# A change to a kernel

A Trainium2 kernel in raw Bass. Each change is traced through the code before it is run; then its result is given, and at the end why.

## The inputs

From the reference program:

~~~python
D_MODEL = 1024
BATCH = 1
SEQ = 512
DEPTH = 1
MEM_LEN = 256
MLA_HEADS = 8
QK_NOPE = 64
QK_ROPE = 32
V_HEAD = 64
Q_LORA = 256
KV_LORA = 256
ROPE_THETA = 10000.0
Q_BLOCK = 128
S5_GROUP_CH = 16
S5_WIDTH = 512
S5_GROUPS = S5_WIDTH // S5_GROUP_CH
S5_STATE = 64
DT_MIN = 1e-3
DT_MAX = 1e-1
XATTN_HEADS = 4
XATTN_HEAD_DIM = 128
N_EXPERTS = 64
TOP_K = 8
N_EXPERT_GROUPS = 8
TOPK_GROUPS = 4
EXPERT_FF = 256
SHARED_FF = 256
ROUTED_SCALE = 2.5
MOE_BLOCK = 128
LN_EPS = 1e-5
RMS_EPS = 1e-6
DEEPNORM_ALPHA = (2.0 * DEPTH) ** 0.25
DEEPNORM_BETA = (8.0 * DEPTH) ** -0.25
IN_SIZES = (Q_LORA, KV_LORA, QK_ROPE, S5_WIDTH, D_MODEL, D_MODEL)
IN_WIDTH = sum(IN_SIZES)
IN_OFFSETS = tuple(int(v) for v in np.cumsum(IN_SIZES)[:-1])
_first_inputs = first_inputs
_narrow_inputs = first_inputs
D_MIX = D_MODEL
D_A = D_MIX // 2
D_B = D_MIX - D_A
HEAD_DIM = 64
H_A = D_A // HEAD_DIM
H_B = D_B // HEAD_DIM
N_KV = 2
GQA = H_B // N_KV
D_KV = N_KV * HEAD_DIM
CHUNK = 128
N_GATES = 3
def setup_inputs(seed=0):
    out = dict(first_inputs(seed))
    for name, value in second_inputs(seed + 1).items():
        if name != "x":
            out[name + "_2"] = value
    return out
def setup_inputs(seed=0):
    import zlib
    import numpy as np
    out = dict(_drawn_inputs(seed))
    spreads = {}
    factors = {}
    for name, (base, spread) in spreads.items():
        noise = np.random.default_rng([zlib.crc32(name.encode()), seed]).standard_normal(out[name].shape)
        drawn = base * np.exp(spread * noise) if base else spread * noise
        out[name] = __import__('jax').numpy.asarray(drawn.astype(out[name].dtype))
    for name, factor in factors.items():
        out[name] = (out[name] * factor).astype(out[name].dtype)
    return out
~~~

## The kernel

This version passes the check below. Parts that the changes do not touch are left out, as marked.

~~~python
from contextlib import ExitStack
import numpy as np
import concourse.bass as bass
from concourse import mybir
F32 = mybir.dt.float32
I32 = mybir.dt.int32
U32 = mybir.dt.uint32
ALU = mybir.AluOpType
ACT = mybir.ActivationFunctionType
AX = mybir.AxisListType.X
P = 128
T = 512
NT = T // P
D = 1024
KD = D // P
NMEM = 256
H1, NOPE, ROPE = 8, 64, 32
# ... lines 18 to 72 left out
class Plan:
    def __init__(self, order, banks):
        self.n, self.read, self.by, self.where, self.before = {}, {}, {}, {}, {}
# ... lines 76 to 101 left out
        return [(w, i) for w, i, _ in self.order[:n - 1] if self.where[w, i] == bank][-1]
    def full(self, name, i):
# ... lines 104 to 111 stand in the diff
    def s5_in(i):
        add("s5r", i, "dve")
        add("s5i", i, "dve")
    def s5_out(i):
        if i % 4 == 3:
            add("s5y", i // 4, "dve")
    for i in range(4):
        add("u", i, "act")
    for t in range(NT):
        add("hqkv", t, "act")
        s5_in(t)
# ... lines 123 to 128 stand in the diff
        add("q", h, "dve")
        if h % 3 == 0:
            s5_in(4 + h // 3)
        if h % 3 == 1:
            s5_out(2 + h // 3)
    for c in range(4):
        add("kn", c, "act")
    s5_in(7)
# ... lines 137 to 163 stand in the diff
        add("mix", i, "dve")
    for h in range(XH):
# ... lines 166 to 258 left out
            add("fd", 2 * DOWN_PARTS.index(p) + t, "act" if p == "p1" else "dve")
    return o
# ... lines 261 to 276 stand in the diff
    p += [("mix", k, ("mix", 7)) for k in range(8)]
    p += [("kx", h, ("kx", h)) for h in range(4)]
# ... lines 279 to 299 left out
def host_stream(w):
# ... lines 301 to 323 left out
    krope = np.concatenate([kr, kr, ks, ks], 1)
    qh = []
    for h in range(H1):
# ... lines 327 to 329 left out
    ukv = w_ukv.reshape(256, H1, 128)
# ... lines 331 to 344 left out
    make = {
        "u": lambda i: a_panel(w_in, 544 + i * P), "hqkv": lambda i: two(w_in, i, 0),
        "krope": lambda i: a_panel(krope, 0), "q": lambda i: pair(qh, i, 4), "kn": lambda i: pair(kn, i, 4),
        "v": lambda i: two(vv, 0, 0), "gm": lambda i: a_panel(w_in, gmla0 + i * P),
        "ym": lambda i: pair(w["w_mla_o"][0], i, 2), "gs": lambda i: a_panel(w_in, gs50 + i * P),
# ... lines 350 to 444 left out
def build(nc, a, out, scratch):
    plan = Plan(psum_order(), 8)
    with ExitStack() as ctx:
# ... lines 448 to 452 left out
        def tile(name, i):
            return bank[plan.where[name, i]]
        slab1, slab2, slab3, slab4 = [sb(f"slab{i}", 4096) for i in range(1, 5)]
        slab6, slab7, slab8, slab9 = [sb(f"slab{i}", 2048) for i in range(6, 10)]
        work = sb("work", 6656)
        s5x = sb("s5x", 5120)
# ... lines 459 to 474 left out
        def fm(slab, k, at=0):
            return slab[:, at + k * T:at + (k + 1) * T]
# ... lines 477 to 485 left out
        xT = slab1
        qhat, khat = slab2, slab3
        hq = work[:, 0:2048].rearrange("p (t n) -> p t n", t=4)
        hT = work[:, 2048:4096]
        v_tok = slab6[:, :].rearrange("p (t n) -> p t n", t=4)
        oT = slab7
        rope_k, krope, krope_t = slab7[:, 0:512], slab7[:, 512:1024], slab7[:, 1024:1536]
        s5tmp = slab7[:, 1536:2048]
        uT = slab8
        yT = slab9
# ... lines 496 to 507 left out
        def probs(v, qt, w=None):
            w = (qt + 1) * P if w is None else w
            at = (v % 2) * 1280 + pofs[qt]
            return work[:, at:at + w]
        def probsT(v):
# ... lines 513 to 519 stand in the diff
        kxT = slab8[:, 0:1024].rearrange("p (h n) -> p h n", h=4)
        vx = slab8[:, 1024:2048].rearrange("p (t n) -> p t n", t=2)
        x1T, xqT, oxT, x2, x2T = slab1, slab7, slab9, slab4, slab2
# ... lines 523 to 530 left out
        def xprobs(h, qt):
            at = (h % 2) * 1280 + qt * 256
            return work[:, at:at + 256]
        rt_at = [0]
        def rt(n):
# ... lines 536 to 538 left out
            return work[:, at:at + n]
# ... lines 540 to 546 left out
        sd_w = work[:, 4608:6656]
# ... lines 548 to 559 left out
        gsilu = [slab9[0:CAP, 512 * b:512 * b + FF] for b in range(2)]
        hid = [slab9[0:CAP, 512 * b + FF:512 * b + 2 * FF] for b in range(2)]
        hidT = [slab9[:, 1024 + 256 * b:1024 + 256 * b + 2 * CAP] for b in range(2)]
        gu_w = [ring[:, 0:4096], ring[:, 4096:8192], slab1[:, :], slab2[:, :]]
        dn_w = [ring[:, 8192:10240], ring[:, 10240:12288], slab3[:, 0:2048], slab3[:, 2048:4096]]
        SLOT_HOME = {0: "work", 1: "ring_lo", 2: "ring_hi", 3: "slab1", 4: "work", 5: "slab2", 6: "slab1", 7: "ring_lo"}
        homes = {"work": work[:, 0:4096], "ring_lo": ring[:, 0:4096], "ring_hi": ring[:, 4096:8192], "slab1": slab1[:, :], "slab2": slab2[:, :]}
        yslot = {k: [homes[h][:, t * D:(t + 1) * D] for t in range(NT)] for k, h in SLOT_HOME.items()}
        nth_use = {k: sum(SLOT_HOME[j] == h for j in range(k + 1)) for k, h in SLOT_HOME.items()}
        diag = {5: [s5x[:, 2048 + t * P:2048 + (t + 1) * P] for t in range(NT)],
                4: [s5x[:, 2560 + t * P:2560 + (t + 1) * P] for t in range(NT)],
                7: [work[:, 4096 + t * P:4096 + (t + 1) * P] for t in range(NT)]}
# ... lines 572 to 576 left out
        wsT = work[:, 0:1024].rearrange("p (h n) -> p h n", h=8)
# ... lines 578 to 583 left out
        aT = slab9
# ... lines 585 to 590 left out
        bsq = slab9
# ... lines 592 to 596 left out
        def nsa_p(w, j, q, k0=0, k1=None):
            at = (w % 2) * 2560
            return work[:, at + tri_at(j, q, k0):at + tri_at(j, q, q + 1 if k1 is None else k1)]
# ... lines 600 to 608 left out
        tb1, tb2, tb3, tb4 = [blocks(work[:, 1024 * i:1024 * i + 1024]) for i in range(4)]
# ... lines 610 to 612 left out
        def kept(n, i):
            at = 4096 + 1024 * (n % 2) + 256 * i
            return work[:, at:at + 256]
# ... lines 616 to 621 left out
        UNITS = FT
        PART = {p: i for i, p in enumerate(("p1", "p2", "p5", "p6", "p7", "p3", "p4"))}
        READ = {p: i for i, p in enumerate(("p2", "p6", "p5 first", "p7", "p5", "p3", "p4"))}
# ... lines 625 to 638 left out
        xb, yb = g_blocks(xT, (0, 2048), 4), g_blocks(yT, (0, 1024), 2)
# ... lines 640 to 696 left out
        tiny = sm(8)
        psum_full = sem("psum_full")
        act_evac = sem("act_evac")
        dve_evac = sem("dve_evac")
# ... lines 701 to 712 left out
        merged_ready = sem("merged_ready")
# ... lines 714 to 739 left out
        sums_ready, t_ready, gate_ready, actf_ready = sem("sums_ready"), sem("t_ready"), sem("gate_ready"), sem("actf_ready")
# ... lines 741 to 757 left out
        def _(sp):
# ... lines 759 to 777 left out
            for j in range(2):
                sp.dma_start(xT[:, 2048 * j:2048 * (j + 1)], a["x_fm"][:, 2048 * j:2048 * (j + 1)]).then_inc(in_x[j], 16)
# ... lines 780 to 868 left out
        def _(pe):
            closed = [0]
            def free(name, i):
                key = plan.before[name, i]
                if key:
                    pe.wait_ge(act_evac if plan.by[key] == "act" else dve_evac, plan.done(*key))
# ... lines 875 to 878 left out
            def evac(name, i):
                pe.wait_ge(act_evac if plan.by[name, i] == "act" else dve_evac, plan.done(name, i))
            def need(what, i):
                n = panel_at[what, i]
                pe.wait_ge(landed[slot(n)], 16 * uses(n))
            def product(name, i, lhs, rhs, dst=None, new=True, last=True):
                if new:
                    free(name, i)
                dst = tile(name, i)[:, :] if dst is None else dst
                for k in range(len(lhs)):
                    mm = nc.tensor.matmul(dst, lhs[k], rhs[k], start=(k == 0), stop=(k == len(lhs) - 1))
                if last:
                    close(mm, name, i)
                return mm
# ... lines 893 to 897 left out
            def mcols(what, i, kn, at=0):
                p = panel(what, i)
                return [p[:, (at + k) * P:(at + k + 1) * P] for k in range(kn)]
            def s5_in(i):
                r = slice(32 * (i % 4), 32 * (i % 4) + 32)
                for name, m in (("s5r", b_re), ("s5i", b_im)):
                    product(name, i, [m[r, i // 4, :]], [fm(uT, i // 4)[r, :]])
            def s5_out(i):
                if i % 4 == 0:
                    free("s5y", i // 4)
                pe.wait_ge(s5_x, i + 1)
                r = slice(32 * (i % 4), 32 * (i % 4) + 32)
                dst = tile("s5y", i // 4)[r, :]
                nc.tensor.matmul(dst, c_re[:, i, :], s5xr[i % 2], start=True, stop=False)
                mm = nc.tensor.matmul(dst, c_im[:, i, :], s5xi[i % 2], start=False, stop=True)
                if i % 4 == 3:
                    close(mm, "s5y", i // 4)
                else:
                    mm.then_inc(s5_used, 1)
            def nsa_scores(w, m):
                i, br, q, j = w // 2, w % 2, m // 2, m % 2
                r = slice(64 * j, 64 * j + 64)
                product("s2", 8 * w + m, [fm(q2T, i)[r, q * P:(q + 1) * P]], [(ksT, kwT)[br][r, 0:(q + 1) * P]],
# ... lines 921 to 948 left out
            for i in range(4):
                need("u", i)
                free("u", i)
                w = mcols("u", i, KD)
                for k in range(KD):
                    if i == 0 and k % 4 == 0:
                        pe.wait_ge(in_x[k // 4], 16)
                    mm = nc.tensor.matmul(tile("u", i)[:, :], w[k], fm(xT, k), start=(k == 0), stop=(k == KD - 1))
                close(mm, "u", i)
            for t in range(NT):
                if t == 0:
                    for k in range(4):
                        need("hqkv", k)
                product("hqkv", t, [fm(xT, k)[:, t * P:(t + 1) * P] for k in range(KD)],
# ... lines 963 to 967 left out
                s5_in(t)
            s5_out(0)
# ... lines 970 to 975 stand in the diff
            for h in range(H1):
                if h == 0:
                    evac("hT", 1)
                if h % 4 == 0:
                    need("q", h // 4)
                product("q", h, mcols("q", h // 4, 2, 2 * (h % 4)), [fm(hT, k) for k in range(2)])
                if h % 3 == 0:
                    s5_in(4 + h // 3)
                if h % 3 == 1:
                    s5_out(2 + h // 3)
            need("kn", 0)
            evac("hT", 3)
            for c in range(4):
                product("kn", c, mcols("kn", 0, 2, 2 * c), [fm(hT, 2 + k) for k in range(2)])
            s5_in(7)
            s5_out(5)
            need("v", 0)
# ... lines 993 to 1002 stand in the diff
                    pe.wait_ge(khat_ready, h // 4 + 1)
                    for qt in range(NT):
# ... lines 1005 to 1010 left out
                if h >= 2:
# ... lines 1012 to 1017 left out
                    for k in range(NT):
# ... lines 1019 to 1043 stand in the diff
                    key = plan.last_before("memT" if n == 0 else "kc", i)
                    pe.wait_ge(act_evac if plan.by[key] == "act" else dve_evac, plan.done(*key))
# ... lines 1046 to 1070 left out
            for n in range(G_UNITS):
                q, kind = n // 3, n % 3
                if kind < 2:
                    for m in (2 * q, 2 * q + 1):
                        need(("gs", "glu")[kind], m)
# ... lines 1076 to 1080 left out
                    g_unit(n, 2, g_weights(n), lambda i: g_sums(n, i), yb, yt, 4)
                if n >= G_UNITS - 4:
# ... lines 1083 to 1089 stand in the diff
                    for k in range(KD):
                        need("mix", k)
                product("mix", i, [fm(merged, k)[:, t * P:(t + 1) * P] for k in range(KD)],
                        [panel("mix", k)[:, half * 512:half * 512 + 512] for k in range(KD)])
            for h in range(XH):
                need("kx", h)
                if h == 0:
                    evac("memT", 3)
                product("kx", h, mcols("kx", h, KD), [memT[:, k * 256:(k + 1) * 256] for k in range(KD)],
                        tile("kx", h)[:, 0:256])
            for t in range(2):
                if t == 0:
                    for k in range(4):
                        need("vx", k)
                product("vx", t, [memT[:, k * 256 + t * P:k * 256 + (t + 1) * P] for k in range(KD)],
# ... lines 1105 to 1108 left out
            for h in range(XH):
                need("xq", h)
# ... lines 1111 to 1113 left out
                product("xq", h, mcols("xq", h, KD), [fm(x1T, k) for k in range(KD)])
            for h in range(XH + 2):
                if h < XH:
                    evac("xq", h)
                    evac("kx", h)
                    for qt in range(NT):
                        product("xs", 4 * h + qt, [fm(xqT, h)[:, qt * P:(qt + 1) * P]], [kxT[:, h, :]],
                                tile("xs", 4 * h + qt)[:, 0:256])
                if h >= 2:
# ... lines 1123 to 1126 left out
                    product("xo", g, [vx[:, k, g * P:(g + 1) * P] for k in range(2)],
# ... lines 1128 to 1134 left out
            for i in range(8):
                t, half = i // 2, i % 2
                if i == 0:
                    for k in range(4):
                        need("xa", k)
                product("xa", i, [fm(oxT, k)[:, t * P:(t + 1) * P] for k in range(4)],
# ... lines 1141 to 1177 left out
            for c in range(2):
                for name in ("sg", "su"):
                    need(name, c)
                    free(name, c)
                    w = mcols(name, c, KD)
# ... lines 1183 to 1316 left out
            for i in range(8):
                t, half = i // 2, i % 2
                if i == 0:
                    for k in range(KD):
                        need("uv", k)
                if half == 0:
                    evac("hT2", 2 * t + 1)
                product("uv", i, [fm(h2T, k)[:, t * P:(t + 1) * P] for k in range(KD)],
# ... lines 1325 to 1327 left out
            for z, c in ((0, None), (None, 0), (1, None), (2, None), (None, 1)):
                if z is None:
                    need("kc", c)
                    product("kc", c, mcols("kc", c, KD), [fm(h2T, k) for k in range(KD)])
# ... lines 1332 to 1337 left out
            for t in range(NT):
                if t == 0:
                    for k in range(4):
                        need("vs", k)
                product("vs", t, [fm(h2T, k)[:, t * P:(t + 1) * P] for k in range(KD)],
# ... lines 1343 to 1345 left out
            for h in range(8):
                product("sv", h, [wsT[:, h, :]], [vg[:, :, 64 * h:64 * h + 64]],
                        tile("sv", h)[:, 0:256].rearrange("p (c d) -> p c d", c=4))
            evac("kc", 1)
            for what, name, x, j0 in (("w1k", "ck", kcA, 0), ("w1v", "ck", vcA, 2)):
                for k in range(4):
                    need(what, k)
# ... lines 1353 to 1386 left out
            for k in range(4):
                need("woa", k)
            evac("aT", 3)
            for i in range(8):
                t, half = i // 2, i % 2
                product("woa", i, [fm(aT, k)[:, t * P:(t + 1) * P] for k in range(4)],
                        [panel("woa", k)[:, half * 512:half * 512 + 512] for k in range(4)])
            for qt in range(NT):
# ... lines 1395 to 1401 stand in the diff
                nsa_scores(0, m)
            for w in range(NW + 2):
# ... lines 1404 to 1438 left out
            for i in range(8):
                t, half = i // 2, i % 2
                if i == 0:
                    for k in range(4):
                        need("wob", k)
                product("wob", i, [fm(bT, k)[:, t * P:(t + 1) * P] for k in range(4)],
# ... lines 1445 to 1485 left out
            for n in range(2):
                name = ("fg", "fu")[n]
                need(name, 0)
                need(name, 1)
# ... lines 1490 to 1505 left out
            for n in range(2, UNITS):
                name, j = ("fg", "fu")[n % 2], n // 2
                need(name, 2 * j)
                need(name, 2 * j + 1)
# ... lines 1510 to 1519 left out
            def plain_steps(k):
                need("fd", 2 * k)
# ... lines 1522 to 1550 left out
            for k in range(KH):
                for t in range(2):
                    down_step("p5", t, k, s1_at(k)[:, t * P:(t + 1) * P], t1_at(k))
                if k % 2 == 0:
                    need("fb", k // 2)
# ... lines 1556 to 1563 left out
        def _(act):
            def full(name, i):
                act.wait_ge(psum_full, plan.full(name, i))
            def copy(name, i, dst, src, scale=1.0):
                full(name, i)
                nc.scalar.activation(dst, src, ACT.Copy, scale=scale).then_inc(act_evac, 1)
# ... lines 1570 to 1575 left out
            def s5_tables(i):
                act.wait_ge(s5_frac, i + 1)
                if i >= 2:
                    act.wait_ge(s5_x, i - 1)
                c, s = s5cos[i % 2], s5sin[i % 2]
                nc.scalar.activation(c, s5f, ACT.Abs).then_inc(act_step, 1)
                astep[0] += 1
                nc.scalar.activation(s, s5f, ACT.Sin, scale=SIN_SCALE)
                act.wait_ge(act_step, astep[0])
                nc.scalar.activation(c, c, ACT.Sin, scale=-SIN_SCALE, bias=half_pi).then_inc(s5_tab, 1)
                if i + 1 < NST:
                    s5_rounds(i + 1)
            astep = [0]
            def exp(name, n, m, dst, width, freed):
# ... lines 1590 to 1592 left out
                nc.scalar.activation(dst, tile(name, n)[:, 0:width], ACT.Exp, bias=nmax[:, m % 4:m % 4 + 1],
                                     accum_out=rsum[:, m % 4:m % 4 + 1]).then_inc(act_evac, 1)
# ... lines 1595 to 1614 left out
            s5_tables(0)
            for i in range(4):
                copy("u", i, fm(uT, i), tile("u", i)[:, :])
            for t in range(NT):
                copy("hqkv", t, hq[:, t, :], tile("hqkv", t)[:, :])
                act.wait_ge(act_evac, plan.done("hqkv", t))
                for b in range(2):
                    nc.scalar.activation(fm(hT, 2 * (t % 2) + b)[:, 0:256], hq[:, t, 256 * b:256 * b + 256], ACT.Square,
                                         accum_out=sumsq[:, 2 * t + b:2 * t + b + 1]).then_inc(sumsq_ready, 1)
# ... lines 1624 to 1629 stand in the diff
            for i in range(4, 7):
                s5_tables(i)
            act.wait_ge(krope_ready, 1)
            for i in range(2):
                dst = khat[64:128, 4 * i * T:4 * (i + 1) * T].rearrange("p (h n) -> p h n", h=4)
                nc.scalar.activation(dst, krope[64:128, :].unsqueeze(1).broadcast_to([64, 4, T]), ACT.Copy).then_inc(khat_ready, 1)
            for c in range(4):
                full("kn", c)
                nc.scalar.activation(fm(khat, 2 * c)[0:64, :], tile("kn", c)[0:64, :], ACT.Copy)
                nc.scalar.activation(fm(khat, 2 * c + 1)[0:64, :], tile("kn", c)[64:128, :], ACT.Copy).then_inc(act_evac, 1)
# ... lines 1640 to 1650 stand in the diff
                            ("pt", 4 * (h - 2) + qt) if h >= 2 else None)
                if h >= 2:
# ... lines 1653 to 1658 stand in the diff
                        full("pt", 4 * g + qt)
                        if g >= 2:
                            full("o", g - 2)
                        nc.scalar.activation(probsT(g)[:, 0:qt + 1, qt * P:(qt + 1) * P],
                                             tile("pt", 4 * g + qt)[:, 0:(qt + 1) * P].rearrange("p (k n) -> p k n", n=P),
                                             ACT.Copy).then_inc(act_evac, 1)
# ... lines 1665 to 1682 stand in the diff
            for t in range(2):
                act.dma_start(memtok[t], a["mem"][t * P:(t + 1) * P, :]).then_inc(in_mem, 16)
# ... lines 1685 to 1688 left out
            for n in range(G_UNITS):
# ... lines 1690 to 1693 left out
                if n % 3 < 2:
                    act.wait_ge(unit_read, 7 * n + 7)
                    x = g_out(n)
                    nc.scalar.activation(x, x, ACT.Sigmoid).then_inc(gate_ready, 1)
                if n >= G_UNITS - 4:
# ... lines 1699 to 1704 left out
                    i.then_inc(act_evac, 1)
            for h in range(XH):
                copy("kx", h, kxT[:, h, :], tile("kx", h)[:, 0:256])
            for t in range(2):
                copy("vx", t, vx[:, t, :], tile("vx", t)[:, :])
            for c in range(1, KD, 2):
                copy("x1T", c, fm(x1T, c), tile("x1T", c)[:, :])
# ... lines 1712 to 1714 left out
            for h in range(XH):
                copy("xq", h, fm(xqT, h), tile("xq", h)[:, :], XD ** -0.5)
            for h in range(XH + 2):
# ... lines 1718 to 1721 left out
                if h >= 2:
                    copy("xo", h - 2, fm(oxT, h - 2), tile("xo", h - 2)[:, :])
                if 1 <= h <= XH:
                    g = h - 1
                    for qt in (1, 3):
# ... lines 1727 to 1729 left out
                        nc.scalar.activation(probsT(g)[:, 0:2, qt * P:(qt + 1) * P],
                                             tile("xpt", 4 * g + qt)[:, 0:256].rearrange("p (k n) -> p k n", n=P),
                                             ACT.Copy).then_inc(act_evac, 1)
            for c in range(1, KD, 2):
                full("x2T", c)
                nc.scalar.activation(fm(x2T, c), tile("x2T", c)[:, :], ACT.Identity, scale=col("ln2_g", c),
                                     bias=col("ln2_b", c)).then_inc(act_evac, 1)
            act.wait_ge(lg_parts, 1)
            copy("lgT", 0, lgT, tile("lgT", 0)[:, :])
            full("lg", 0)
            nc.scalar.activation(score, tile("lg", 0)[:, 0:256], ACT.Sigmoid).then_inc(act_evac, 1)
# ... lines 1741 to 1743 left out
            for c in range(2):
                full("sg", c)
                nc.scalar.activation(shsig[c], tile("sg", c)[:, :], ACT.Silu).then_inc(act_evac, 1)
# ... lines 1747 to 1835 left out
            def tile_turned(t):
                for h in range(2):
# ... lines 1838 to 1842 left out
                    i.then_inc(act_evac, 1)
            def uv_out(i):
                full("uv", i)
                nc.scalar.activation((ug, vg)[i % 2][:, i // 2, :], tile("uv", i)[:, :], ACT.Gelu_apprx_tanh).then_inc(act_evac, 1)
# ... lines 1847 to 1864 left out
            act.wait_ge(act_evac, plan.done("uv", 7))
# ... lines 1866 to 1868 left out
            for z in range(Z_UNITS):
# ... lines 1870 to 1874 left out
                if z < 2:
                    act.wait_ge(unit_read, 7 * n + 7)
                    nc.scalar.activation(z_out[z], z_out[z], ACT.Copy, scale=64 ** -0.5).then_inc(gate_ready, 1)
            for t in range(NT):
                full("vs", t)
                nc.scalar.activation(vsw[:, t, :], tile("vs", t)[:, 0:256], ACT.Copy)
                nc.scalar.activation(gates[:, t, :], tile("vs", t)[:, 256:280], ACT.Copy).then_inc(act_evac, 1)
            act.wait_ge(cmp_ready, 1)
            nc.scalar.activation(gates, gates, ACT.Sigmoid).then_inc(act_ready, 1)
            for c in range(4):
                full("ck", c)
                dst = (h1k, h1v)[c // 2][:, c % 2, :].rearrange("p (j n) -> p j n", j=2)[:, :, 0:NC_]
                nc.scalar.activation(dst, tile("ck", c)[:, 0:62].rearrange("p (j n) -> p j n", j=2),
                                     ACT.Gelu_apprx_tanh).then_inc(act_evac, 1)
            act.wait_ge(dve_evac, plan.done("sv", 7))
# ... lines 1890 to 1895 left out
            i.then_inc(act_evac, 1)
# ... lines 1897 to 1903 left out
            def nsa_exp(w, m):
                q, j = m // 2, m % 2
                at = 8 * (w % 2) + m
                act.wait_ge(dve_evac, plan.done("s2", 8 * w + m))
# ... lines 1908 to 1910 left out
            def nsa_turned(w, m):
# ... lines 1912 to 1917 left out
                nc.scalar.activation(nsa_pT(w, 512 * m, 512 * m + 512), tile("pt2", 5 * w + m)[:, :], ACT.Copy).then_inc(act_evac, 1)
            for w in range(NW + 2):
# ... lines 1920 to 1932 left out
                if w >= 2 and w % 2 == 1:
# ... lines 1934 to 1936 left out
                    nc.scalar.activation(fm(bT, i), tile("o2", i)[:, :], ACT.Copy, scale=col("out_b", i)).then_inc(act_evac, 1)
                if 1 <= w <= NW:
                    nsa_turned(w - 1, 4)
            def half_turned(i):
# ... lines 1941 to 1945 left out
                ins.then_inc(act_evac, 1)
# ... lines 1947 to 1953 left out
            for n in range(1, UNITS):
# ... lines 1955 to 1958 left out
                if n % 2 == 1:
                    act.wait_ge(unit_read, 7 * (F0 + n) if n > 1 else 7 * F0 + 13)
                    x = unit_out(n - 1)
                    nc.scalar.activation(x, x, ACT.Silu).then_inc(gate_ready, 1)
# ... lines 1963 to 1965 left out
        def _(dve):
# ... lines 1967 to 1974 left out
            def full(name, i):
                dve.wait_ge(psum_full, plan.full(name, i))
            def ts(out_, in_, s1, s2, op0, op1=ALU.bypass):
                return nc.vector.tensor_scalar(out_, in_, s1, s2, op0, op1)
            def tt(out_, x, y, op):
                return nc.vector.tensor_tensor(out_, x, y, op)
            def stt(out_, x, s, y, op0, op1):
                return nc.vector.scalar_tensor_tensor(out_, x, s, y, op0, op1)
            def copy(name, i, dst, src):
                full(name, i)
                nc.vector.tensor_copy(dst, src).then_inc(dve_evac, 1)
# ... lines 1986 to 2003 left out
            for b, dst in ((0, rope_q[:, :]), (1, rope_k)):
                link(ts(krope, rope_k, col("freq", b), None, ALU.mult))
                link(ts(tiny[:, 0:1], col("phase", b), 0.25, None, ALU.mult))
                link(ts(krope_t, krope, 1.0 / (2 * np.pi), tiny[:, 0:1], ALU.mult, ALU.add))
                link(ts(krope_t, krope_t, MAGIC, None, ALU.add))
                link(ts(krope_t, krope_t, MAGIC, None, ALU.subtract))
                link(stt(krope, krope_t, -TWO_PI_HI, krope, ALU.mult, ALU.add))
                link(stt(krope, krope_t, -TWO_PI_LO, krope, ALU.mult, ALU.add))
                link(ts(tiny[:, 1:2], col("phase", b), np.pi / 2, None, ALU.mult))
                link(ts(krope, krope, tiny[:, 1:2], PI_LIM, ALU.add, ALU.min))
                ts(dst, krope, -PI_LIM, None, ALU.max).then_inc(rope_arg, 1)
# ... lines 2015 to 2020 left out
            def s5_core(i):
                dve.wait_ge(s5_tab, 2 * i + 2)
                c, s = s5cos[i % 2], s5sin[i % 2]
                zr, zi = s5zr[i % 2], s5zi[i % 2]
                if i >= 1:
                    dve.wait_ge(s5_z, i)
                if i >= 2:
                    dve.wait_ge(s5_x, i - 1)
                full("s5r", i)
                tt(s5wr, tile("s5r", i)[:, :], c, ALU.mult)
                tt(zr, tile("s5r", i)[:, :], s, ALU.mult).then_inc(dve_evac, 1)
                full("s5i", i)
                tt(s5wi, tile("s5i", i)[:, :], c, ALU.mult)
                tt(zi, tile("s5i", i)[:, :], s, ALU.mult).then_inc(dve_evac, 1)
                if i + 1 < NST:
                    s5_turns(i + 1)
                dve.wait_ge(dve_evac, plan.done("s5i", i))
                tt(s5wr, s5wr, zi, ALU.add)
                link(tt(s5wi, s5wi, zr, ALU.subtract))
                m = mag[:, i:i + 1].broadcast_to([P, T])
                nc.vector.tensor_tensor_scan(zr, m, s5wr, 0.0, ALU.mult, ALU.add)
                nc.vector.tensor_tensor_scan(zi, m, s5wi, 0.0, ALU.mult, ALU.add).then_inc(s5_z, 1)
            def s5_y(j):
                full("s5y", j)
                stt(fm(yT, j), fm(uT, j), col("s5_d", j), tile("s5y", j)[:, :], ALU.mult, ALU.add).then_inc(dve_evac, 1)
                dve.wait_ge(dve_evac, plan.done("s5y", j))
                nc.vector.tensor_copy(tiny[:, 2:3], tiny[:, 0:1]).then_inc(y_ready, 1)
# ... lines 2048 to 2107 left out
            for i in range(3):
                s5_core(i)
            dve.wait_ge(sumsq_ready, 8)
            dve.wait_ge(act_evac, plan.done("hqkv", 3))
# ... lines 2112 to 2116 left out
            s5_core(3)
            dve.wait_ge(rope_tab, 2)
            full("krope", 0)
            tt(krope[64:128, :], tile("krope", 0)[0:64, :], rope_k[0:64, :], ALU.mult)
            tt(krope_t[64:128, :], tile("krope", 0)[64:128, :], rope_k[64:128, :], ALU.mult).then_inc(dve_evac, 1)
            dve.wait_ge(dve_evac, plan.done("krope", 0))
            tt(krope[64:128, :], krope[64:128, :], krope_t[64:128, :], ALU.add).then_inc(krope_ready, 1)
            for h in range(H1):
                full("q", h)
                tt(fm(qhat, h), tile("q", h)[:, :], rope_q[:, :], ALU.mult).then_inc(dve_evac, 1)
                if h % 3 == 0:
                    s5_core(4 + h // 3)
# ... lines 2129 to 2135 stand in the diff
                                        negate=True).then_inc(max_ready, 1)
            def softmax_scale(name, i, p, gates_=None):
                dve.wait_ge(act_evac, plan.done(name, i + 3))
# ... lines 2139 to 2151 left out
                                      tile(name, i)[:, 0:width].rearrange("p (k n) -> p k n", n=P)).then_inc(dve_evac, 1)
            for h in range(H1 + 2):
# ... lines 2154 to 2179 stand in the diff
                    dve.wait_ge(unit_part, 7 * n + PART[p] + 1)
                    if part:
                        dve.wait_ge(unit_read, 7 * n + part)
                    tt(dst, bank_of(p), y, ALU.add).then_inc(unit_read, 1)
# ... lines 2184 to 2215 left out
            full("ym", KD - 1)
# ... lines 2217 to 2219 left out
            for n in range(G_UNITS):
                q, kind = n // 3, n % 3
# ... lines 2222 to 2234 stand in the diff
                    x = merged[:, 1024 * q:1024 * q + 1024]
                    tt(x, x, v, ALU.add).then_inc(merged_ready, 2)
# ... lines 2237 to 2242 left out
            def residual(name, dst, res):
                for t in range(NT):
# ... lines 2245 to 2249 left out
                    dve.wait_ge(dve_evac, plan.done(name, 2 * t + 1))
# ... lines 2251 to 2258 left out
            for c in range(0, KD, 2):
                copy("x1T", c, fm(x1T, c), tile("x1T", c)[:, :])
# ... lines 2261 to 2271 left out
            def xa_half(t, half):
# ... lines 2273 to 2276 left out
                dve.wait_ge(dve_evac, plan.done("xa", i))
# ... lines 2278 to 2297 left out
            dve.wait_ge(act_evac, plan.done("lg", 0))
# ... lines 2299 to 2346 left out
            def shared_hidden(c):
                full("su", c)
                dve.wait_ge(act_evac, plan.done("sg", c))
# ... lines 2350 to 2352 left out
            n, done = pick(0, score), []
            for k in range(TOPK):
                if k >= 2:
                    dve.wait_ge(dve_step, done[k - 2])
# ... lines 2357 to 2360 left out
            dve.wait_ge(dve_step, done[-1])
# ... lines 2362 to 2367 left out
            dve.wait_ge(dve_evac, plan.done("pos", 0))
# ... lines 2369 to 2470 left out
            def slots_added(t):
# ... lines 2472 to 2476 left out
                dve.wait_ge(dve_evac, plan.done("sd", 2 * t + 1))
# ... lines 2478 to 2526 left out
            dve.wait_ge(act_evac, plan.done("hT2", 7))
# ... lines 2528 to 2544 left out
            dve.wait_ge(act_evac, plan.done("vs", 3))
# ... lines 2546 to 2553 left out
            for qt in range(NT):
# ... lines 2555 to 2558 left out
                dve.wait_ge(dve_evac, plan.done("sc", qt))
# ... lines 2560 to 2636 left out
            dve.wait_ge(dve_evac, plan.done("sb", 0))
# ... lines 2638 to 2652 left out
            for t in range(NT):
# ... lines 2654 to 2658 left out
                dve.wait_ge(dve_evac, plan.done("wob", 2 * t + 1))
# ... lines 2660 to 2671 left out
            dve.wait_ge(act_evac, plan.done("h4T", 7))
            dve.wait_ge(dve_evac, plan.done("h4T", 6))
# ... lines 2674 to 2676 left out
                def add(n, dst, p, y, part=None):
                    dve.wait_ge(unit_part, 7 * F0 + unit_at(n, p) + 1)
                    if part:
                        dve.wait_ge(unit_read, 7 * F0 + read_at(n, part) + 1)
                    tt(dst, unit_bank(n, p), y, ALU.add).then_inc(unit_read, 1)
# ... lines 2682 to 2696 left out
            for n in range(UNITS):
# ... lines 2698 to 2700 left out
                    dve.wait_ge(actf_ready, j - 1)
                if n >= 2:
# ... lines 2703 to 2709 stand in the diff
            dve.wait_ge(unit_part, 7 * (F0 + UNITS))
            dve.wait_ge(unit_read, 7 * (F0 + UNITS))
            dve.wait_ge(actf_ready, KH)
            def down_sums(k):
# ... lines 2714 to 2721 left out
                done = 4 * (F0 + UNITS) + 8 * k
                tt(s1_at(k), a21, a22, ALU.add).then_inc(sums_ready, 1)
                tt(t1_at(k), w12, w11, ALU.subtract).then_inc(sums_ready, 1)
                dve.wait_ge(sums_ready, done + 1)
                tt(s2_at(k), s1_at(k), a11, ALU.subtract).then_inc(sums_ready, 1)
                dve.wait_ge(sums_ready, done + 2)
# ... lines 2728 to 2730 left out
                dve.wait_ge(sums_ready, done + 3)
                tt(s4_at(k), a12, s2_at(k), ALU.subtract).then_inc(sums_ready, 1)
                dve.wait_ge(sums_ready, done + 4)
# ... lines 2734 to 2742 left out
            def read(p, t):
                dve.wait_ge(dve_evac, plan.done("fd", 2 * DOWN_PARTS.index(p) + t))
            for t in range(2):
# ... lines 2746 to 2748 left out
                dve.wait_ge(act_evac, plan.done("fd", t))
# ... lines 2750 to 2785 left out
        def _(pool):
# ... lines 2787 to 2800 left out
            nc.gpsimd.memset(tiny, 0.0)
# ... lines 2802 to 2886 left out
            with pool.If(n_ov > 0):
                pool.wait_ge(xtr_full, NE)
                nc.gpsimd.tensor_copy(tiny[:, 4:5], minus_half[:, 0:1]).then_inc(ov["idx"], 1)
# ... lines 2890 to 2986 left out
~~~

## The check

Each version is built for the chip and then run in the instruction-level simulator with its race detector on. The run must end, and the outputs must be finite and agree with the reference within bounds. A version can fail by a data race, a semaphore race, a deadlock, NaN or inf, wrong values, a read of memory that it has not written, or a refusal by the build. The simulator fills memory that was never written with NaN and refuses most reads of bytes that still belong to an earlier tile.

## Change 1, to the kernel above

~~~diff
--- before.py
+++ after.py
@@ -104,8 +104,8 @@
         return self.n[name, i]
     def done(self, name, i):
         return self.read[name, i]
-ATT_IN = {2: 9, 5: 10}
-ATT_OUT = {0: 6, 1: 7, 2: 8, 5: 9, 8: 10}
+GM_FIRST, GM_LAST = 6, 7
+S5_AT = {**{h: 8 + h for h in range(6)}, 8: 14, 9: 15}
 def psum_order():
     o = []
     add = lambda name, i, by: o.append((name, i, by))
@@ -123,6 +123,7 @@
     s5_out(0)
     add("krope", 0, "dve")
     s5_out(1)
+    add("gm", GM_FIRST, "act")
     for c in range(4):
         add("hT", c, "act")
     for h in range(H1):
@@ -137,27 +138,29 @@
     s5_out(5)
     for t in range(NT):
         add("v", t, "act")
-    s5_in(8)
     for h in range(H1 + 2):
-        if h in ATT_OUT:
-            s5_out(ATT_OUT[h])
         if h < H1:
             for qt in range(NT):
                 add("s", 4 * h + qt, "act")
         if h >= 2:
             add("o", h - 2, "act")
-        if h in ATT_IN:
-            s5_in(ATT_IN[h])
+        if h < GM_FIRST:
+            add("gm", h, "act")
+        if h in S5_AT:
+            s5_in(S5_AT[h])
         if 1 <= h <= H1:
             for qt in range(NT):
                 add("pt", 4 * (h - 1) + qt, "act" if qt % 2 else "dve")
+        if h < H1:
+            s5_out(6 + h)
     for m in range(KD):
-        add("gm", m, "act")
-        if m < 5:
-            s5_in(11 + m)
+        if m == 6:
+            add("gm", GM_LAST, "act")
+        if m == 7:
+            s5_out(15)
         add("ym", m, "dve")
-        if 2 <= m < 7:
-            s5_out(9 + m)
+        if m == 4:
+            s5_out(14)
     for c in range(4):
         add("memT", c, "act")
     for i in range(8):
@@ -261,16 +264,16 @@
 G_UNITS = 3 * KD // 2
 Z_UNITS = 3
 F0 = G_UNITS + Z_UNITS
+SIGS = GM_FIRST + 1
 def panel_plan():
     p = [("u", i, ("u", i)) for i in range(4)]
     p += [("hqkv", i, ("hqkv", 3)) for i in range(4)]
-    p += [("krope", 0, ("krope", 0))]
+    p += [("krope", 0, ("krope", 0)), ("gm", GM_FIRST, ("gm", GM_FIRST))]
     p += [("q", i, ("q", 4 * i + 3)) for i in range(2)]
     p += [("kn", 0, ("kn", 3)), ("v", 0, ("v", 3))]
-    for m in range(KD):
-        p += [("gm", m, ("gm", m))]
-        if m % 2 == 0:
-            p += [("ym", m // 2, ("ym", m + 1))]
+    p += [("gm", m, ("gm", m)) for m in range(GM_FIRST)]
+    p += [("ym", i, ("ym", 2 * i + 1)) for i in range(3)]
+    p += [("gm", GM_LAST, ("gm", GM_LAST)), ("ym", 3, ("ym", 7))]
     for q in range(KD // 2):
         p += [("gs", m, ("unit", 3 * q)) for m in (2 * q, 2 * q + 1)]
         p += [("glu", m, ("unit", 3 * q + 2)) for m in (2 * q, 2 * q + 1)]
@@ -513,7 +516,7 @@
             at = 2560 + (v % 2) * 2048
             return work[:, at:at + 2048].rearrange("p (k n) -> p k n", k=4)
         merged = slab2
-        sig_a = [fm(work, 0), fm(work, 1)]
+        gm_home = {m: fm(slab9, 3) if m == GM_FIRST else fm(merged, m) for m in range(KD)}
         xtok, x1 = slab3, slab4
         memtok = [work[:, 3072:4096], work[:, 4096:5120]]
         memT = slab6
@@ -970,6 +973,10 @@
             need("krope", 0)
             product("krope", 0, mcols("krope", 0, KD), [fm(xT, k) for k in range(KD)])
             s5_out(1)
+            def gm(m):
+                need("gm", m)
+                product("gm", m, mcols("gm", m, KD), [fm(xT, k) for k in range(KD)])
+            gm(GM_FIRST)
             for c in range(4):
                 pe.wait_ge(norm_ready, NORM["hq"] + 4)
                 turn("hT", c, [hq[:, t, c * P:(c + 1) * P] for t in range(NT)])
@@ -993,10 +1000,7 @@
             for t in range(NT):
                 product("v", t, [fm(hT, 2 + k)[:, t * P:(t + 1) * P] for k in range(2)],
                         [panel("v", 0)[:, k * 512:(k + 1) * 512] for k in range(2)])
-            s5_in(8)
             for h in range(H1 + 2):
-                if h in ATT_OUT:
-                    s5_out(ATT_OUT[h])
                 if h < H1:
                     evac("q", h)
                     evac("kn", h // 2)
@@ -1019,25 +1023,29 @@
                         mm = nc.tensor.matmul(tile("o", g)[r, k * P:T], v_tok[:, k, 64 * g:64 * g + 64],
                                               probsT(g)[:, k, k * P:T], start=(k == 0), stop=(k == NT - 1))
                     close(mm, "o", g)
-                if h in ATT_IN:
-                    s5_in(ATT_IN[h])
+                if h < GM_FIRST:
+                    gm(h)
+                if h in S5_AT:
+                    s5_in(S5_AT[h])
                 if 1 <= h <= H1:
                     g = h - 1
                     for qt in range(NT):
                         pe.wait_ge(probs_ready, 4 * g + qt + 1)
                         turn("pt", 4 * g + qt, [probs(g, qt)[:, k * P:(k + 1) * P] for k in range(qt + 1)])
+                if h < H1:
+                    s5_out(6 + h)
             for m in range(KD):
-                need("gm", m)
-                product("gm", m, mcols("gm", m, KD), [fm(xT, k) for k in range(KD)])
-                if m < 5:
-                    s5_in(11 + m)
+                if m == 6:
+                    gm(GM_LAST)
+                if m == 7:
+                    s5_out(15)
                 if m % 2 == 0:
                     need("ym", m // 2)
                 if m == 0:
                     evac("o", 7)
                 product("ym", m, mcols("ym", m // 2, 4, 4 * (m % 2)), [fm(oT, k) for k in range(4)])
-                if 2 <= m < 7:
-                    s5_out(9 + m)
+                if m == 4:
+                    s5_out(14)
             def g_product(n, p, w, x, kn):
                 i = PART[p]
                 if n in (0, G_UNITS):
@@ -1083,7 +1091,7 @@
                     c = n - (G_UNITS - 4)
                     pe.wait_ge(norm_ready, NORM["mem"] + 2)
                     turn("memT", c, [memtok[t][:, (2 * c + j) * P:(2 * c + j + 1) * P] for j in range(2) for t in range(2)])
-            pe.wait_ge(merged_ready, 2 * KD)
+            pe.wait_ge(merged_ready, KD)
             for i in range(8):
                 t, half = i // 2, i % 2
                 if i == 0:
@@ -1395,7 +1403,7 @@
                 pe.wait_ge(cmp_exp, NT + qt + 1)
                 turn("pct", qt, [scs[:, qt, 4 * j:4 * j + 4, :].rearrange("p h n -> p (h n)") for j in range(2)])
             evac("vs", 3)
-            pe.wait_ge(gate_ready, KD + 2)
+            pe.wait_ge(gate_ready, SIGS + KD + 2)
             evac("vcc", 0)
             evac("pct", 3)
             for m in range(4):
@@ -1624,6 +1632,7 @@
                     act.wait_ge(sumsq_ready, 2 * t + b + 1)
                 if t < 3:
                     s5_tables(t + 1)
+            copy("gm", GM_FIRST, gm_home[GM_FIRST], tile("gm", GM_FIRST)[:, :])
             for c in range(4):
                 g = col("q_norm_g", c) if c < 2 else col("kv_norm_g", c - 2)
                 copy("hT", c, fm(hT, c), tile("hT", c)[:, :], g)
@@ -1640,11 +1649,10 @@
             s5_tables(7)
             for t in range(NT):
                 copy("v", t, v_tok[:, t, :], tile("v", t)[:, :])
-            s5_tables(8)
             act.dma_start(scratch["y"][0:CAP * PITCH, :], a["zeros"].broadcast_to([CAP * PITCH, D])).then_inc(y_pad, 16)
             for h in range(H1 + 2):
-                if h in ATT_IN:
-                    s5_tables(ATT_IN[h])
+                if h in S5_AT and h < H1:
+                    s5_tables(S5_AT[h])
                 if h < H1:
                     for qt in range(NT):
                         exp("s", 4 * h + qt, 4 * h + qt, probs(h, qt), (qt + 1) * P,
@@ -1653,6 +1661,10 @@
                     g = h - 2
                     r = slice(64 * (g % 2), 64 * (g % 2) + 64)
                     copy("o", g, fm(oT, g // 2)[r, :], tile("o", g)[r, :])
+                if h < GM_FIRST:
+                    copy("gm", h, gm_home[h], tile("gm", h)[:, :])
+                if h == H1:
+                    s5_tables(S5_AT[h])
                 if 1 <= h <= H1:
                     g = h - 1
                     for qt in (1, 3):
@@ -1665,18 +1677,14 @@
             def gelu(j):
                 act.wait_ge(y_ready, j + 1)
                 nc.scalar.activation(fm(yT, j), fm(yT, j), ACT.Gelu_apprx_tanh).then_inc(gelu_ready, 1)
-            gelu(0)
-            gelu(1)
-            for m in range(KD):
-                if m < 5:
-                    s5_tables(11 + m)
-                if m == 5:
-                    gelu(2)
-                full("gm", m)
-                if m >= 2:
-                    act.wait_ge(merged_ready, m - 1)
-                nc.scalar.activation(sig_a[m % 2], tile("gm", m)[:, :], ACT.Sigmoid).then_inc(act_evac, 1)
-            gelu(3)
+            act.wait_ge(act_evac, plan.done("gm", GM_FIRST - 1))
+            for m in range(GM_FIRST + 1):
+                nc.scalar.activation(fm(merged, m), gm_home[m], ACT.Sigmoid).then_inc(gate_ready, 1)
+            s5_tables(15)
+            full("gm", GM_LAST)
+            nc.scalar.activation(gm_home[GM_LAST], tile("gm", GM_LAST)[:, :], ACT.Sigmoid).then_inc(act_evac, 1)
+            for j in range(NT):
+                gelu(j)
             act.dma_start(gb[:, 0:D], a["rows"][0:1, :].broadcast_to([P, D])).then_inc(in_ln, 16)
             act.dma_start(gb[:, D:2 * D], a["rows"][1:2, :].broadcast_to([P, D])).then_inc(in_ln, 16)
             act.dma_start(xtok[:, :], a["x_tm"]).then_inc(in_xtok, 16)
@@ -2129,7 +2137,6 @@
                 if h == 4:
                     s5_y(0)
             s5_core(7)
-            s5_core(8)
             def softmax_max(name, i, m, width):
                 full(name, i)
                 nc.vector.tensor_reduce(nmax[:, m % 4:m % 4 + 1], tile(name, i)[:, 0:width], AX, ALU.max,
@@ -2154,26 +2161,28 @@
                 if h < H1:
                     for qt in range(NT):
                         softmax_max("s", 4 * h + qt, 4 * h + qt, (qt + 1) * P)
-                if h == 1:
-                    s5_y(1)
-                if h in ATT_IN:
-                    s5_core(ATT_IN[h])
+                if h in S5_AT and h < H1:
+                    s5_core(S5_AT[h])
                 if 1 <= h <= H1:
                     g = h - 1
                     for qt in (0, 2):
                         turned("pt", 4 * g + qt, g, qt, (qt + 1) * P, "o" if g >= 2 else None, g - 2)
+                if h in (1, 5):
+                    s5_y(1 + h // 4)
                 if h < H1:
                     softmax_scale("s", 4 * h, lambda qt: probs(h, qt))
             for m in range(KD):
-                if m < 5:
-                    s5_core(11 + m)
+                if m < 2:
+                    s5_core(14 + m)
+                if m == 7:
+                    s5_y(3)
                 full("ym", m)
-                dve.wait_ge(act_evac, plan.done("gm", m))
-                tt(fm(merged, m), tile("ym", m)[:, :], sig_a[m % 2], ALU.mult).then_inc(dve_evac, 1)
-                dve.wait_ge(dve_evac, plan.done("ym", m))
-                nc.vector.tensor_copy(tiny[:, 3:4], tiny[:, 0:1]).then_inc(merged_ready, 1)
-                if m % 4 == 2:
-                    s5_y(2 + m // 4)
+                if m == GM_LAST:
+                    dve.wait_ge(act_evac, plan.done("gm", m))
+                else:
+                    dve.wait_ge(gate_ready, m + 1)
+                tt(fm(merged, m), tile("ym", m)[:, :], fm(merged, m), ALU.mult).then_inc(dve_evac, 1)
+            dve.wait_ge(dve_evac, plan.done("ym", KD - 1))
             def add_parts(n, x, kept_at, bank_of):
                 p1, u2, u3, u4 = [kept_at(i) for i in range(4)]
                 def add(dst, p, y, part=None):
@@ -2222,13 +2231,13 @@
                 if kind == 0:
                     dve.wait_ge(act_evac, plan.done("gm", KD - 1))
                     if q > 0:
-                        dve.wait_ge(merged_ready, KD + 2 * q)
+                        dve.wait_ge(merged_ready, 2 * q)
                 add_parts(n, g_out(n), lambda i: g_kept(n, i), lambda p: bank[PART[p]][:, 0:256])
                 if n + 2 < G_UNITS:
                     g_weight_sums(n + 2)
                 if kind == 2:
                     a, b, v = g_out(n - 2), g_out(n - 1), g_out(n)
-                    dve.wait_ge(gate_ready, 2 * q + 2)
+                    dve.wait_ge(gate_ready, SIGS + 2 * q + 2)
                     link(tt(a, a, b, ALU.mult))
                     dve.wait_ge(unit_read, 7 * n + 7)
                     link(tt(v, v, a, ALU.mult))
@@ -2703,7 +2712,7 @@
                     add_parts(F0 + n, x, lambda i: kept(n, i), lambda p: unit_bank(n, p))
                 if n % 2 == 1:
                     dve.wait_ge(unit_read, 7 * (F0 + n) + 7)
-                    dve.wait_ge(gate_ready, KD + 2 + j + 1)
+                    dve.wait_ge(gate_ready, SIGS + KD + 2 + j + 1)
                     tt(x, x, unit_out(n - 1), ALU.mult).then_inc(actf_ready, 1)
                 if 0 < n < UNITS - 2:
                     weight_sums(n + 2)
~~~

### Trace

1. The diff, in order.
- Constants: `ATT_IN`/`ATT_OUT` go. `GM_FIRST=6`, `GM_LAST=7`, `S5_AT={0:8,...,5:13,8:14,9:15}` arrive.
- `psum_order`: gm 6 after krope, gm 0..5 inside attention, gm 7 at m=6. S5 inputs 8..15 and outputs 6..15 move. This touches PSUM banks and the counts of `psum_full`, `act_evac`, `dve_evac`.
- `panel_plan`: gm/ym panels reordered, `SIGS=7`.
- `gm_home` replaces `sig_a`: slab9 block 3 for m=6, `merged` (slab2) blocks otherwise.
- PE: the same moves; `merged_ready` wait becomes `KD`; `gate_ready` wait gains `SIGS`.
- ACT: gm copies, seven Sigmoids on `gate_ready`, tables moved, gelus grouped.
- DVE: cores moved, `s5_y` moved, multiply in place in `merged`, `merged_ready` increments removed, later thresholds changed.

2. Panels. PE needs krope, gm 6, q, kn, v, gm 0..5, ym 0, 1, 2 (m=0,2,4), gm 7, ym 3 (m=6). `panel_plan` lists exactly that order, and `("ym", 2*i+1)` gives last uses 1, 3, 5. This closes.

3. Is qhat still being read when gm lands on it? In trip h, ACT writes `fm(merged, h)`, the bytes of `fm(qhat, h)`. PE issues score h before `gm(h)`, and ACT's `copy` waits `full("gm", h)`. The Trainium skill (TensorE: Matmul & The Clock Gate) says matmuls complete in program order, so that full count covers the score reads. First trip h=0, middle h=3, last h=5 have the same shape. Blocks 6 and 7 are written after the attention loop. Closed by `full`.

4. gm 6 rests in `fm(slab9, 3)`, which is also `fm(yT, 3)`. `s5_y(3)` runs on DVE at m=7. At m=6 DVE already waited `gate_ready >= 7`, and the seventh Sigmoid is the one that reads slab9. Closed by `dve.wait_ge(gate_ready, m + 1)`.

5. Is each gm copy visible to its Sigmoid on the same engine? `act.wait_ge(act_evac, plan.done("gm", GM_FIRST - 1))` covers gm 0..5 and the earlier gm 6. gm 7 goes straight from PSUM and DVE waits its `act_evac`.

6. Semaphore totals. `gate_ready`: 7 Sigmoids, then 8 gate increments in the G units, then 2 in Z. Thresholds 7+2q+2 (9, ..., 15), 7+8+2=17 and 17+j+1 agree. `merged_ready`: 2 for each of four q, so 8 = `KD`; the wait at q=3, kind 0 is 6, which is right. The DVE reread of `merged` is covered by the new wait on `done("ym", 7)`.

7. ACT evacuation order. Per trip the plan has s, o, gm, odd pt; ACT runs exp, copy o, copy gm, odd pt. gm 6 precedes hT in both. The tail has gm 7 alone. These agree.

8. DVE evacuation order, plan against code.
- h=0: plan s5r/s5i 8, with no pt yet. DVE: core 8. Same.
- h=1: plan s5r/s5i 9, pt 0, pt 2, then s5y 1 (output 7). DVE: core 9, turned 0 and 2, `s5_y(1)`. Same.
- h=5: core 13, pt 16 and 18, s5y 2 (output 11). DVE `s5_y(1 + 5//4)` = 2. Same.
- h=8: the plan adds `s5_in(14)` before pt 28 and pt 30. DVE has `if h in S5_AT and h < H1`, so core 14 does not run there; it turns pt 28 and 30. Core 14 comes in the ym loop by `s5_core(14 + m)`. The orders differ.
- Tail: core 15, ym 0 in the plan; DVE runs core 14, ym 0, core 15, ym 1. The plan puts `s5_in(15)` at h=9, before ym 0, so this order differs too.

9. What do the counts become? Let N be `dve_evac` before h=8. If `read` counts in list order (the lines filling it are left out, but `evac` and `free` compare it with a running count), the plan gives s5r14=N+1, s5i14=N+2, pt28=N+3, pt30=N+4, s5r15=N+5, s5i15=N+6, ym0=N+7. The actual increments are pt28=N+1, pt30=N+2, s5r14=N+3, s5i14=N+4, ym0=N+5, s5r15=N+6, s5i15=N+7, ym1=N+8.

10. Effect inside core 14. After `tt(zi, ...).then_inc(dve_evac, 1)` (value N+4) comes `dve.wait_ge(dve_evac, plan.done("s5i", i))`, a wait for N+2, already met by pt 30. Next is `tt(s5wr, s5wr, zi, ALU.add)`, which reads `zi`. In core 15 the wait is N+6, met by s5r15, while the `zi` product is N+7. There `s5_turns` is skipped, since `i + 1 < NST` fails for i=15 if `NST` is 16, the count of S5 steps here. So the write of `zi` and its read are adjacent on DVE with no effective wait. The Trainium skill (VectorE: DVE Perf Modes) says the DRAIN does not make a same-engine read-after-write safe.

11. Could something else close core 15? Between the `zi` multiply and the add stand only the `NST` branch and that wait. The wait value N+6 comes from the `zr` multiply, two instructions earlier. It orders `s5wr` and `zr`, but neither `s5wi` nor `zi`. No printed line orders them.

12. Effect on PE. A bank reuse after s5r15 or s5i15 waits N+5 or N+6, which ym 0 and s5r15 meet; the s5i15 bank may be overwritten while DVE has yet to read it. The left-out bank assignment decides how soon. PE's wait for pt 30 before o 7 asks for N+4, which is late rather than early, and core 14 does not depend on o 7, so that wait ends.

13. Deadlock check. ACT tables 15 need `s5_frac` 16 from DVE's core 14 step, which precedes ym 0. Output 14 at m=4 needs x 15 and output 15 at m=7 needs x 16, both after cores 14 and 15 at m=0 and 1. ym 1 on DVE waits behind core 15, whose tables follow the Sigmoids. A remaining question is trips h=2..5, where gm adds one bank use ahead of s5i; `s5_rounds` is left out, so no cycle is shown.

14. Weighing. Buffers, panels and gate counts hold. The fault that follows from printed lines is the DVE order around pt 28/30, core 14, ym 0 and core 15 against the planned counts. It leaves the read of `zi` in core 15 unordered on every schedule, and possibly a PSUM bank overwritten before its read. The forecast is an unordered access found by the race detector, ahead of any wrong value. The doubt lies in the left-out `Plan` lines.

Verdict before the run: it fails with a data race (chance of passing: 20 in 100).

### Result

The version failed with a data race.

~~~text
RaceCondition: Single-core race (core 0)
READ(s5x) without proper synchronization with prior op WRITE(s5x) which is DVE instruction #345, but this READ is only synchronized with DVE instructions through #343.
Prior Instruction I-7727 : DVE TensorTensor out=[dt.float32@s5x_set+2048:[[5120, 128], [1, 512]]] in=[dt.float32@bank6_set:[[512, 128], [1, 512]], dt.float32@slab4_set+3072:[[4096, 128], [1, 512]]] op=AluOpType.mult  update:S[dve_evac]++1
Current Instruction I-7729 : DVE TensorTensor wait:S[dve_evac]>=60 out=[dt.float32@slab4_set+3584:[[4096, 128], [1, 512]]] in=[dt.float32@slab4_set+3584:[[4096, 128], [1, 512]], dt.float32@s5x_set+2048:[[5120, 128], [1, 512]]] op=AluOpType.add 
~~~

## Trying a fix

Step 10 found it. `S[dve_evac]>=60` is the planned `done("s5i", 15)`, met by the `zr` product (#343). The `zi` product #345 into `s5x` raises the count to 61, and I-7729 reads it unordered. Cores 14 and 15 must evacuate where `psum_order` and PE place them, trips 8 and 9.

~~~diff
--- before.py
+++ after.py
@@ -2162,5 +2162,5 @@
                     for qt in range(NT):
                         softmax_max("s", 4 * h + qt, 4 * h + qt, (qt + 1) * P)
-                if h in S5_AT and h < H1:
+                if h in S5_AT:
                     s5_core(S5_AT[h])
                 if 1 <= h <= H1:
@@ -2173,6 +2173,4 @@
                     softmax_scale("s", 4 * h, lambda qt: probs(h, qt))
             for m in range(KD):
-                if m < 2:
-                    s5_core(14 + m)
                 if m == 7:
                     s5_y(3)
~~~

The DVE counts become 55 and 56 for core 14, 57 and 58 for `pt` 28 and 30, 59 and 60 for core 15, 61 for `ym` 0, as planned. Core 14 waits for tables 14, which follow `o` 6; core 15 waits for tables 15, which need core 14 and the Sigmoids, not `ym`. No cycle shows in the printed lines. The left-out bank plan and a fault hidden in the later gate units remain the main risks. Chance of passing: 84 in 100.

The patched version passed the check.

In the printed lines the DVE order now matches the planned counts, and the pass fits that; nothing was run on a chip. It cures the fault. `ym` 0 gives up its place ahead of core 15, and `pt` 28/30 theirs ahead of core 14. "Cores 14 and 15 must evacuate where" PE has them, "trips 8 and 9", is too strong: moving the plan and PE could also have aligned them. No run shows whether core 15 placed ahead of `ym` 0, with core 14 still after `pt` 28 and 30, would have passed; core 14's own wait would then still be met early.

## Why change 1 failed

The rule is a skill page's: the DRAIN does not make a same-engine read-after-write safe, and a stale tail was measured there, so a chip can be harmed (not run). Before the change, `s5_core(11 + m)` preceded `ym` m in plan and code alike, so `done("s5i", i)` named the `zi` product itself.

Core 14's wait was also two increments early. Likely the left-out body of `s5_turns(15)` ordered its read, a helper that core 15 lacks.

The trace in hindsight. Steps 8 to 11 decided it. Step 14 names the pt 28/30 swap with core 14 beside `ym` 0. That swap left the total of its four increments unchanged, so for core 15 only `ym` 0 shifted the count; for core 14 the swap did leave its own wait early. The result fits the reading in step 9 that `done` is a running count. Step 12's early bank reuse follows from the same counts, but no run showed it, and it rests on the left-out bank assignment. With the patched version's order, the planned counts for those banks, 59 and 60, are the actual ones.

To carry over. When evacuations move between loops and waits use counts from a planned order, list each engine's actual increments beside the plan. Check the final trip, where a skipped helper such as `s5_turns` may remove the ordering that hid a wrong count.
